# A change to a kernel

A Trainium2 kernel in Tile. Each change is traced through the code before it is run; then its result is given, and at the end why.

## The inputs

From the reference program:

~~~python
D_MODEL = 1024
BATCH = 1
SEQ = 1024
DEPTH = 2
GRID_W = 64
CTX_LEN = 256
HEAD_DIM = 64
RWKV_HEADS = 6
GQA_Q_HEADS = 6
GQA_KV_HEADS = 2
GQA_REP = GQA_Q_HEADS // GQA_KV_HEADS
NA_HEADS = 4
RWKV_W = RWKV_HEADS * HEAD_DIM
GQA_W = GQA_Q_HEADS * HEAD_DIM
GQA_KV_W = GQA_KV_HEADS * HEAD_DIM
NA_W = NA_HEADS * HEAD_DIM
D_MIX = RWKV_W + GQA_W + NA_W
DECAY_RANK = 32
ICLR_RANK = 32
RWKV_CONV_W = 3 * RWKV_W + 2 * DECAY_RANK + 2 * ICLR_RANK
RWKV_SPLIT = (RWKV_W, 2 * RWKV_W, 3 * RWKV_W, 3 * RWKV_W + 2 * DECAY_RANK)
_SPLIT_SIZES = (RWKV_CONV_W, RWKV_W, GQA_W, GQA_KV_W, GQA_KV_W, GQA_W, NA_W, NA_W, NA_W, NA_W)
D_IN = sum(_SPLIT_SIZES)
SPLIT_POINTS = tuple(int(s) for s in np.cumsum(_SPLIT_SIZES)[:-1])
Q_BLOCK = 128
NA_WIN_ROWS = 8
NA_WIN_COLS = 16
ROPE_THETA = 10000.0
DEEPNORM_ALPHA = (2 * DEPTH) ** 0.25
DEEPNORM_BETA = (8 * DEPTH) ** -0.25
LN_EPS = 1e-5
RMS_EPS = 1e-6
GN_EPS = 64e-5
kernel_name = 'hymba_style_rwkv7_gqa_natten_dit'
def setup_inputs(seed: int = 0) -> dict:
    key = jax.random.key(seed)
    ks = jax.random.split(key, 24)
    def n(k, shape):
        return jax.random.normal(k, shape, jnp.float32)
    inv_d = D_MODEL ** -0.5
    return {
        'x': n(ks[0], (BATCH, SEQ, D_MODEL)),
        'c': n(ks[1], (BATCH, D_MODEL)),
        'ctx': n(ks[2], (BATCH, CTX_LEN, D_MODEL)),
        'c_ctx': n(ks[3], (D_MODEL,)),
        'w_mod': n(ks[4], (DEPTH, D_MODEL, 3 * D_MODEL)) * (0.5 * inv_d),
        'b_mod': 0.01 * n(ks[5], (DEPTH, 3 * D_MODEL)),
        'w_in': n(ks[6], (DEPTH, D_MODEL, D_IN)) * inv_d,
        'w_out': n(ks[7], (DEPTH, D_MIX, D_MODEL)) * (DEEPNORM_BETA * D_MIX ** -0.5),
        'rwkv_conv': jnp.array([0.25, 0.5, 0.25], jnp.float32)[None, :, None]
                     + 0.05 * n(ks[8], (DEPTH, 3, RWKV_CONV_W)),
        'decay_w0': n(ks[9], (DEPTH, 2, RWKV_W)),
        'decay_w2': 0.1 * n(ks[10], (DEPTH, 2, DECAY_RANK, RWKV_W)),
        'iclr_a0': 0.5 * n(ks[11], (DEPTH, 2, RWKV_W)),
        'iclr_a2': 0.1 * n(ks[12], (DEPTH, 2, ICLR_RANK, RWKV_W)),
        'rwkv_k_k': 0.85 + 0.05 * n(ks[13], (DEPTH, RWKV_W)),
        'rwkv_k_a': 1.0 + 0.05 * n(ks[14], (DEPTH, RWKV_W)),
        'rwkv_r_k': 0.1 * n(ks[15], (DEPTH, RWKV_HEADS, HEAD_DIM)),
        'rwkv_gn_g': 1.0 + 0.05 * n(ks[16], (DEPTH, RWKV_W)),
        'rwkv_gn_b': 0.01 * n(ks[17], (DEPTH, RWKV_W)),
        'gqa_q_norm': 1.0 + 0.05 * n(ks[18], (DEPTH, HEAD_DIM)),
        'gqa_k_norm': 1.0 + 0.05 * n(ks[19], (DEPTH, HEAD_DIM)),
        'na_rpb': 0.1 * n(ks[20], (DEPTH, NA_HEADS, 2 * NA_WIN_ROWS - 1, 2 * NA_WIN_COLS - 1)),
        'ln_g': 1.0 + 0.05 * n(ks[21], (DEPTH, D_MODEL)),
        'ln_b': 0.01 * n(ks[22], (DEPTH, D_MODEL)),
    }
def setup_inputs(seed=0):
    import zlib
    import numpy as np
    out = dict(_drawn_inputs(seed))
    spreads = {}
    factors = {'ctx': 8.0,
     'c_ctx': 5.728,
     'b_mod': 8.0,
     'decay_w2': 8.0,
     'iclr_a0': 3.971,
     'iclr_a2': 4.967,
     'rwkv_k_k': 29.394,
     'rwkv_k_a': 8.0,
     'rwkv_r_k': 2.894,
     'rwkv_gn_g': 8.0,
     'rwkv_gn_b': 64.0,
     'gqa_q_norm': 8.0,
     'gqa_k_norm': 8.0,
     'na_rpb': 64.0,
     'ln_b': 3.888}
    for name, (base, spread) in spreads.items():
        noise = np.random.default_rng([zlib.crc32(name.encode()), seed]).standard_normal(out[name].shape)
        drawn = base * np.exp(spread * noise) if base else spread * noise
        out[name] = __import__('jax').numpy.asarray(drawn.astype(out[name].dtype))
    for name, factor in factors.items():
        out[name] = (out[name] * factor).astype(out[name].dtype)
    return out
~~~

## The kernel

This version passes the check below. Parts that the changes do not touch are left out, as marked.

~~~python
from contextlib import ExitStack
import numpy as np
import concourse.bass as bass
import concourse.tile as tile
from concourse import mybir
F32 = mybir.dt.float32
F32R = mybir.dt.float32r
AF = mybir.ActivationFunctionType
ALU = mybir.AluOpType
AX = mybir.AxisListType
PSUM = bass.MemoryType.PSUM
DRAM = bass.MemoryType.DRAM
D = 1024
T = 1280
TC = 256
TL = 1024
DEPTH = 2
# ... lines 18 to 27 left out
M_R, M_K, M_V, M_DA, M_RG = (0, 1, 2), (3, 4, 5), (6, 7, 8), 9, (10, 11, 12)
M_AQ, M_AK, M_AV, M_AG = (13, 14, 15), 16, 17, (18, 19, 20)
M_NQ, M_NK, M_NV, M_NG = (21, 22), (23, 24), (25, 26), (27, 28)
PC_W, PC_KK, PC_KA, PC_RK, PC_GG, PC_GB, PC_A0, PC_QN, PC_KN, PC_LG, PC_LB, NPC = (
    0, 30, 33, 36, 39, 42, 45, 51, 52, 53, 61, 69)
def body(tc, a):
    nc = tc.nc
    st = ExitStack()
    const = st.enter_context(tc.tile_pool(name="const", bufs=1))
# ... lines 37 to 44 left out
    pp = const.tile([128, DEPTH, NPC], F32, tag="pp", name="pp")
# ... lines 46 to 84 left out
    def mod_steps(groups, pool, psum, rowp, **kw):
        new = lambda: psum.tile([128, 512], F32, tag="pm", name="pm")
# ... lines 87 to 89 left out
        for i, (l, g, k) in enumerate(todo):
            if k == 0:
                pm = new()
# ... lines 93 to 101 left out
    gate_d = dt_("gate_d", [8, 128, T])
# ... lines 103 to 114 left out
    with tc.tile_pool(name="zt", bufs=1) as ztp:
# ... lines 116 to 119 left out
    def open_h(l):
        s1 = ExitStack()
        hp = s1.enter_context(tc.tile_pool(name=f"h{l}", bufs=1, side="right", reuse_waits="tile"))
# ... lines 123 to 132 left out
        eng.tensor_tensor(out=hlo[:, :, sl], in0=tmp, in1=hhi[:, :, sl], op=ALU.subtract)
    def layer_proj(l, hd, lay, mid):
        last = l == DEPTH - 1
        s1, hhi, hlo = hd
        sw = ExitStack()
        wps = [sw.enter_context(tc.tile_pool(name=f"w{l}", bufs=2, reuse_waits="tile"))]
        s2 = ExitStack()
        sp = s2.enter_context(tc.tile_pool(name=f"s{l}", bufs=2, reuse_waits="tile"))
        lay.update(lowrank(l, const, s2.enter_context(tc.tile_pool(name=f"aw{l}", bufs=1, reuse_waits="tile"))))
        aw = lay["aw"]
        op_ = s1.enter_context(tc.tile_pool(name=f"o{l}", bufs=2, side="right", reuse_waits="tile"))
# ... lines 144 to 164 left out
        def proj(m, evac, blocks=(0, 1, 2)):
# ... lines 166 to 168 left out
        def conv_raw():
# ... lines 170 to 172 left out
            def ev(b, ps):
                t0, n = GAP[b]
                nc.scalar.copy(raw[:, 1 + t0:1 + t0 + n], ps)
            return raw, ev
        def conv(m, raw, tag, blocks=(0, 1, 2)):
            o = sp.tile([128, 1281], F32, tag=tag, name=tag)
            c0, c1 = (0, 1281) if 0 in blocks else (257, 1281)
            w = [pp[:, l, PC_W + 10 * i + m:PC_W + 10 * i + m + 1] for i in range(3)]
            nc.vector.tensor_scalar(out=o[:, c0:c1], in0=raw[:, c0 + 1:c1 + 1], scalar1=w[1], scalar2=None, op0=ALU.mult)
            nc.vector.scalar_tensor_tensor(out=o[:, c0:c1], in0=raw[:, c0:c1], scalar=w[0], in1=o[:, c0:c1], op0=ALU.mult, op1=ALU.add)
            nc.vector.scalar_tensor_tensor(out=o[:, c0:c1], in0=raw[:, c0 + 2:c1 + 2], scalar=w[2], in1=o[:, c0:c1], op0=ALU.mult, op1=ALU.add)
            return o
        def conv_proj(m, tag, blocks=(0, 1, 2)):
            raw, ev = conv_raw()
            proj(m, ev, blocks)
            return conv(m, raw, tag, blocks)
        def spill(dst, src, blocks=(0, 1, 2)):
            if 0 in blocks:
                nc.sync.dma_start(out=dst[:, 0:TC], in_=src[:, 0:TC])
            nc.sync.dma_start(out=dst[:, TC:T], in_=src[:, 257:1281])
        blks = (1, 2) if last else (0, 1, 2)
# ... lines 194 to 202 left out
        for i in range(4):
# ... lines 204 to 206 left out
            if i < 2:
                d = sp.tile([98, T], F32R, tag="v", name="zstk")
                nc.vector.memset(stg[96:98, :], 1.0)
                nc.scalar.copy(d, stg[0:98, :])
            else:
                d = sp.tile([96, T], F32R, tag=f"astk{i}", name="astk", bufs=1)
                astk.append(d)
                nc.scalar.copy(d, stg[0:96, :])
            nc.vector.tensor_tensor(out=d[64:96, :], in0=stg[64:96, :], in1=d[64:96, :], op=ALU.subtract)
            if i < 2:
                nc.gpsimd.dma_start(out=zs_d[i], in_=d)
        for c in range(3):
            k = conv_proj(M_K[c], "k") if c else conv(M_K[0], first[1][2][0], "k")
            kkh = sp.tile([128, 1281], F32, tag="kkh", name="kkh", bufs=1)
            nc.scalar.activation(out=kkh, in_=k, func=AF.Square, scale=pp[:, l, PC_KK + c:PC_KK + c + 1])
            r = conv_proj(M_R[c], "r", blks)
            spill(rw_d[0, c], r, blks)
# ... lines 224 to 232 left out
            nc.vector.scalar_tensor_tensor(out=rv, in0=k, scalar=pp[:, l, PC_KK + c:PC_KK + c + 1], in1=rv, op0=ALU.mult, op1=ALU.mult)
# ... lines 234 to 236 left out
            for b in allb:
# ... lines 238 to 244 left out
                for d in range(2):
                    ps = pq.tile([128, 512], F32, tag="pq", name="psa")
                    nc.tensor.matmul(out=ps[:, :n], lhsT=aw[d][0:96, 128 * c:128 * c + 128], rhs=astk[d][:, u0:u0 + n], start=True, stop=True)
                    th = sp.tile([128, 512], F32, tag=f"th{d}", name="th")
                    nc.scalar.activation(out=th[:, :n], in_=ps[:, :n], func=AF.Tanh, scale=0.5, bias=dp[:, l, 6 + 3 * d + c:7 + 3 * d + c])
                    kd = sp.tile([128, 512], F32, tag=f"kd{d}", name="kd")
                    nc.gpsimd.tensor_tensor(out=kd[:, :n], in0=th[:, :n], in1=p2[:, :n], op=ALU.mult)
                    nc.gpsimd.tensor_tensor(out=kd[:, :n], in0=kd[:, :n], in1=p1[:, :n], op=ALU.add)
                    nc.vector.scalar_tensor_tensor(out=th[:, :n], in0=th[:, :n], scalar=1.0, in1=kkh[:, t0:t0 + n], op0=ALU.add, op1=ALU.mult)
                    nc.sync.dma_start(out=rw_d[2 + d, c, :, u0:u0 + n], in_=kd[:, :n])
                    nc.sync.dma_start(out=rw_d[4 + d, c, :, u0:u0 + n], in_=th[:, :n])
                    kds.append(kd)
                if b in blks:
                    nc.gpsimd.tensor_tensor(out=p1[:, :n], in0=kds[0][:, :n], in1=kds[1][:, :n], op=ALU.add)
                    nc.vector.scalar_tensor_tensor(out=p1[:, :n], in0=r[:, t0:t0 + n], scalar=pp[:, l, PC_RK + c:PC_RK + c + 1], in1=p1[:, :n], op0=ALU.mult, op1=ALU.mult)
                    bonus.append((b, p1))
            v = conv_proj(M_V[c], "v")
            for g in range(3):
                tts = range(4 * g, min(4 * g + 4, 10))
                pt = pq.tile([128, 4, 128], F32, tag="pq", name="pt")
                for j, tt in enumerate(tts):
                    c0 = 128 * tt + (1 if tt >= 2 else 0)
# ... lines 267 to 269 left out
                nc.scalar.copy(vt[:, :n, :], pt[:, :n, :])
# ... lines 271 to 280 left out
        s2.close()
        s3 = ExitStack()
        sp = s3.enter_context(tc.tile_pool(name=f"t{l}", bufs=2, reuse_waits="tile"))
        rope = []
        def qk_proj(m, gcol, e, sc, dst, blocks):
            raw = sp.tile([128, T], F32, tag="qr", name="qr")
            sq = sp.tile([128, T], F32, tag="sq", name="sq")
            lo = 0 if 0 in blocks else TC
# ... lines 289 to 292 left out
            proj(m, ev, blocks)
            for b in blocks:
# ... lines 295 to 310 left out
            nc.vector.tensor_tensor(out=raw[:, TC:], in0=raw[:, TC:], in1=rot, op=ALU.add)
            nc.sync.dma_start(out=dst[:, lo:], in_=raw[:, lo:])
        def n_proj(m, scale, dst, blocks):
# ... lines 314 to 318 left out
            proj(m, ev, blocks)
        def g_proj(m, dst, blocks):
            def ev(b, ps):
                t0, n = BLK[b]
                o = op_.tile([128, 512], F32, tag="o", name="o")
                nc.scalar.activation(out=o[:, :n], in_=ps, func=AF.Tanh, scale=0.5)
                nc.vector.scalar_tensor_tensor(out=o[:, :n], in0=o[:, :n], scalar=1.0, in1=ps, op0=ALU.add, op1=ALU.mult)
                nc.sync.dma_start(out=dst[:, t0:t0 + n], in_=o[:, :n])
            proj(m, ev, blocks)
        def pair(dst, i):
            return dst[2 * i:2 * i + 2].rearrange("h d t -> (h d) t")
        qk_proj(M_AK, pp[:, l, PC_KN:PC_KN + 1], 1, 1.0 / 64, pair(k_d, 0), allb)
        qk_proj(M_AQ[0], pp[:, l, PC_QN:PC_QN + 1], 0, 1.0, pair(q_d, 0), blks)
        wvh = sp.tile([128, KT, 384], F32R, tag="wvh", name="wvh", bufs=1)
        wvl = sp.tile([128, KT, 384], F32R, tag="wvl", name="wvl", bufs=1)
        for g in range(4):
            wf = wps[-1].tile([128, 2, 384], F32, tag="wf", name="wf", bufs=1)
            nc.sync.dma_start(out=wf, in_=a["wv"][l, :, 2 * g:2 * g + 2])
            nc.scalar.copy(wvh[:, 2 * g:2 * g + 2], wf)
            nc.gpsimd.tensor_tensor(out=wvl[:, 2 * g:2 * g + 2], in0=wf, in1=wvh[:, 2 * g:2 * g + 2], op=ALU.subtract)
        for i in (1, 2):
            qk_proj(M_AQ[i], pp[:, l, PC_QN:PC_QN + 1], 0, 1.0, pair(q_d, i), blks)
        for tt in range(10):
            tsl = slice(128 * tt, 128 * tt + 128)
            ps = pj.tile([128, 384], F32, tag="pj", name="pv")
            for k in range(KT):
                nc.tensor.matmul(out=ps, lhsT=hhi[:, k, tsl], rhs=wvh[:, k], start=(k == 0), stop=False)
                nc.tensor.matmul(out=ps, lhsT=hhi[:, k, tsl], rhs=wvl[:, k], start=False, stop=False)
                nc.tensor.matmul(out=ps, lhsT=hlo[:, k, tsl], rhs=wvh[:, k], start=False, stop=(k == KT - 1))
# ... lines 348 to 353 stand in the diff
        mid()
        wps.append(s1.enter_context(tc.tile_pool(name=f"v{l}", bufs=2, side="right", reuse_waits="tile")))
        for i, m in enumerate(M_NK):
# ... lines 357 to 364 stand in the diff
            wp = es.enter_context(tc.tile_pool(name="wm", bufs=16, reuse_waits="tile"))
            xp = es.enter_context(tc.tile_pool(name="xs", bufs=4, reuse_waits="tile"))
            pm = es.enter_context(tc.tile_pool(name="pm", bufs=2, space=PSUM))
            wts = list(mod_steps(((0, 1), (0, 0)), wp, pm, lambda: xp.tile([128, 512], F32, tag="ro", name="ro", bufs=2)))
            for b in range(5):
                x = xp.tile([128, KT, 256], F32, tag="x", name="x")
# ... lines 371 to 376 left out
    def lowrank(l, pool, apool):
        zw = [pool.tile([98, 384], F32R, tag=f"zw{d}", name=f"zw{d}") for d in range(2)]
        aw = [apool.tile([96, 384], F32R, tag=f"aw{d}", name=f"aw{d}") for d in range(2)]
        with tc.tile_pool(name=f"lr{l}", bufs=2) as lp:
            for dst, src, w0 in ((zw, "w2", 1), (aw, "a2", 0)):
                for d in range(2):
# ... lines 383 to 386 left out
                    nc.vector.tensor_tensor(out=dst[d][32:64, :], in0=s[32:64, :], in1=dst[d][32:64, :], op=ALU.subtract)
                    if w0:
                        for j in range(2):
                            nc.sync.dma_start(out=s[96 + j:97 + j, :], in_=a["w0"][l, d:d + 1])
                        nc.vector.tensor_copy(dst[d][96:98, :], s[96:98, :])
                        nc.vector.tensor_tensor(out=dst[d][96:98, :], in0=s[96:98, :], in1=dst[d][96:98, :], op=ALU.subtract)
# ... lines 393 to 396 left out
    NW = T // 128
# ... lines 398 to 401 left out
    def rwkv(l, lay):
        last = l == DEPTH - 1
        es = ExitStack()
        rp = es.enter_context(tc.tile_pool(name=f"rw{l}", bufs=1, reuse_waits="tile"))
        r2 = es.enter_context(tc.tile_pool(name=f"rx{l}", bufs=1, reuse_waits="tile"))
        pb = es.enter_context(tc.tile_pool(name=f"pb{l}", bufs=1, space=PSUM))
# ... lines 408 to 418 stand in the diff
        msk = rp.tile([128, 2, 64], F32, tag="msk", name="msk")
        nc.sync.dma_start(out=msk, in_=a["msk"])
        omk = rp.tile([128, 32], F32, tag="omk", name="omk")
        nc.sync.dma_start(out=omk, in_=a["omk"])
        mkl = rp.tile([128, 32], F32, tag="mkl", name="mkl")
        for d in range(2):
            for q in QSA[d]:
                nc.vector.tensor_copy(mkl[q:q + 32], msk[q:q + 32, d, 0:32])
        NG = 4
        G = [rp.tile([128, 4, 3, 2, 128], F32, tag=f"G{i}", name=f"G{i}") for i in range(NG)]
        for g in G:
            for p in range(2):
                o = slice(64 * p, 64 * p + 64)
                nc.vector.tensor_copy(g[o, :, :, p, 64:128],
                                      ident[o, 64 * p:64 * p + 64].unsqueeze(1).unsqueeze(1).to_broadcast([64, 4, 3, 64]))
                if last:
# ... lines 435 to 440 left out
        prep = {}
        pend = []
        def wave_pre(w):
            dc = r2.tile([128, 2, 4, 3], F32, tag="dc", name="dc", bufs=4)
            prep[w] = dict(dc=dc, d=[])
            for d in range(2):
                t0 = 128 * wave_block(w, d)
                need_r = not (last and t0 < TC)
                ld = {}
                for nm, ix in (("r", 0), ("kk", 1), ("kd", 2 + d), ("bd", 4 + d)):
                    if nm == "r" and not need_r:
                        continue
                    t = r2.tile([128, 3, 128], F32, tag="ld" + nm, name="ld" + nm, bufs=2 if nm in ("r", "kk") else 1)
                    nc.sync.dma_start(out=t, in_=rw_d[ix, :, :, t0:t0 + 128].rearrange("c p t -> p c t"))
                    ld[nm] = t
                ps = pa.tile([128, 384], F32, tag="pp", name="psz")
                zs = r2.tile([98, 128], F32R, tag="zs", name="zs", bufs=2)
                nc.gpsimd.dma_start(out=zs, in_=zs_d[d, :, t0:t0 + 128])
                nc.tensor.matmul(out=ps, lhsT=zs, rhs=zw[d], start=True, stop=True)
                th = r2.tile([128, 384], F32, tag="th", name="th")
                nc.scalar.activation(out=th, in_=ps, func=AF.Tanh, scale=0.5)
                nc.vector.tensor_scalar(out=th, in0=th, scalar1=1.0, scalar2=None, op0=ALU.add)
                cu = pa.tile([128, 3, 4, 32], F32, tag="pp", name="pcu")
                for c in range(3):
                    nc.tensor.matmul(out=cu[:, c], lhsT=th[:, 128 * c:128 * c + 128], rhs=tri[:, d], start=True, stop=True)
                lp = r2.tile([128, 3, 4, 33], F32, tag="lp", name="lp", bufs=2)
                iv = r2.tile([128, 3, 4, 32], F32, tag="iv", name="iv")
                o = 1 - d
                nc.gpsimd.memset(lp[:, :, :, 32 * d:32 * d + 1], 1.0)
                nc.scalar.activation(out=lp[:, :, :, o:o + 32], in_=cu, func=AF.Exp, scale=-0.5 * EM05)
                nc.scalar.activation(out=iv, in_=cu, func=AF.Exp, scale=0.5 * EM05)
                nc.vector.tensor_copy(dc[:, d], lp[:, :, :, 32 * o:32 * o + 1].rearrange("p c j o -> p (j o) c"))
                kb = r2.tile([128, 3, 4, 64], F32, tag="kb", name="kb", bufs=2)
                v4 = lambda t: t.rearrange("p c (j t) -> p c j t", t=32)
                nc.vector.tensor_tensor(out=kb[:, :, :, 32 * d:32 * d + 32], in0=v4(ld["kd"]), in1=iv, op=ALU.mult)
                nc.gpsimd.tensor_tensor(out=kb[:, :, :, 32 - 32 * d:64 - 32 * d], in0=v4(ld["bd"]), in1=iv, op=ALU.mult)
                nc.vector.tensor_tensor(out=v4(ld["kk"]), in0=v4(ld["kk"]), in1=lp[:, :, :, d:d + 32], op=ALU.mult)
                if need_r:
                    nc.gpsimd.tensor_tensor(out=v4(ld["r"]), in0=v4(ld["r"]), in1=lp[:, :, :, o:o + 32], op=ALU.mult)
                prep[w]["d"].append((kb, ld["kk"], ld.get("r")))
        def wave_low(w):
            ps = pa.tile([128, 4, 3, 32], F32, tag="pp", name="psl")
            for d in range(2):
                kb, kk, _ = prep[w]["d"][d]
                for j in range(4):
                    for c in range(3):
                        for p in range(2):
                            q = QSA[d][p]
                            rs_ = slice(64 * p, 64 * p + 64)
                            nc.tensor.matmul(out=ps[q:q + 32, j, c, :], lhsT=kb[rs_, c, j, 32 - 32 * d:64 - 32 * d], rhs=kk[rs_, c, 32 * j:32 * j + 32],
                                             start=True, stop=True, tile_position=(64 * p, q))
            low = r2.tile([128, 4, 3, 32], F32, tag="low", name="low")
            nc.vector.tensor_tensor(out=low, in0=ps, in1=mkl.unsqueeze(1).unsqueeze(1).to_broadcast([128, 4, 3, 32]), op=ALU.mult)
            nc.sync.dma_start(out=ls_d[w % 2], in_=low)
            prep[w]["low"] = low
            for d in range(2):
                for p in range(2):
                    q = QSA[d][p]
                    for b in range(2):
                        ln = 64 * d + 24 * (1 - p) + 12 * b
                        nc.sync.dma_start(out=lin[ln:ln + 12], in_=ls_d[w % 2, q + 16 * b:q + 16 * b + 16, :, :, 16 * b:16 * b + 16].rearrange("i j c t -> (j c) i t"))
        def wave_fill(w):
            prep[w]["g"] = []
            for d in range(2):
                kb, kk, r = prep[w]["d"][d]
                g = G[(2 * w + d) % NG]
# ... lines 507 to 513 stand in the diff
        def wave_gram(w):
            for d in range(2):
                g, kb = prep[w]["g"][d], prep[w]["d"][d][0]
                for j in range(4):
                    gt = pa.tile([128, 3, 128], F32, tag="pp", name="gt")
                    for c in range(3):
                        for p in range(2):
                            rs_ = slice(64 * p, 64 * p + 64)
# ... lines 522 to 535 stand in the diff
            e = r2.tile([128, 16, 16], F32, tag="e", name="e")
            nc.gpsimd.memset(e, 0.0)
            nc.gpsimd.memset(e.rearrange("p i t -> p (i t)")[:, 0:256:17], 1.0)
            tmp_ = r2.tile([128, 64], F32, tag="tmp", name="tmp")
            for j in range(15):
                n = 15 - j
                tmp = tmp_[:, 0:n * (j + 1)].rearrange("p (n k) -> p n k", k=j + 1)
                nc.vector.tensor_tensor(out=tmp, in0=nn[:, j + 1:, j:j + 1].to_broadcast([128, n, j + 1]),
                                        in1=e[:, j:j + 1, :j + 1].to_broadcast([128, n, j + 1]), op=ALU.mult)
                nc.vector.tensor_tensor(out=e[:, j + 1:, :j + 1], in0=e[:, j + 1:, :j + 1], in1=tmp, op=ALU.subtract)
            et = r2.tile([128, 16, 16], F32, tag="et", name="et")
# ... lines 547 to 551 left out
                        ln = 64 * d + 24 * (1 - p) + 12 * b
                        for ix, src in ((d, e), (1 - d, et)):
                            nc.sync.dma_start(
                                out=inv_d[w % 2, ix, q + 16 * b:q + 16 * b + 16, :, 16 * b:16 * b + 16].rearrange("i c t -> c i t"),
                                in_=src[ln:ln + 12])
            di = []
            for ix in range(2):
# ... lines 559 to 580 stand in the diff
            gs, dc, tt = pr["g"], pr["dc"], pr["tt"]
            yst = None
            if not (last and w < 2):
                yst = r2.tile([128, 4, 3, 64], F32, tag="yst", name="yst")
            for j in range(4):
                s = 4 * w + j
                x, xn = X[s % NX], X[(s + 1) % NX]
# ... lines 588 to 601 left out
                for f in pend:
                    f()
                pend.clear()
                rsb = r2.tile([128, 3, 64], F32, tag="rsb", name="rsb")
                nc.scalar.copy(rsb, rs)
                for c in range(3):
                    for d in range(2):
                        for p in range(2):
                            q = QSA[d][p]
                            nc.tensor.matmul(out=sa[q:q + 32, c, :], lhsT=tt[q:q + 32, jc[d], c, :], rhs=rsb[q:q + 32, c, :],
                                             start=True, stop=True, tile_position=(q, q))
                for d in range(2):
                    for p in range(2):
                        q = QSA[d][p]
                        eng = nc.scalar.copy if d == 0 else nc.vector.tensor_copy
                        eng(x[q:q + 32, d, :, p, :], sa[q:q + 32])
# ... lines 618 to 622 left out
                if s < 4 * NW - 1:
                    for p in range(2):
                        o = slice(64 * p, 64 * p + 64)
                        nc.vector.tensor_tensor(out=xn[o, :, :, p, :], in0=z[o], in1=dcj(dc[o, 0, j], j), op=ALU.mult)
                if yst is not None:
                    pend.append(lambda j=j, x=x, jc=jc: out_step(w, j, x, jc, gs, yst))
            for f in pend:
                f()
            pend.clear()
        def out_step(w, j, x, jc, gs, yst):
# ... lines 633 to 638 left out
            nc.scalar.copy(yst[:, j], y)
            if j == 3:
                for d in range(2):
                    for p in range(2):
                        q = QSA[d][p]
                        nc.sync.dma_start(out=y_d[d, 128 * w:128 * w + 128, :][:, 192 * p:192 * p + 192].rearrange("(j t) f -> t j f", t=32),
# ... lines 645 to 677 stand in the diff
            for j in range(4):
                st_ = (7 if b < 2 else 47) - 4 * b - j
                nc.sync.dma_start(out=hv(yb)[32 * j:32 * j + 32], in_=y_d[1, 32 * st_:32 * st_ + 32, :])
# ... lines 681 to 687 stand in the diff
            nc.scalar.activation(out=yb, in_=y, func=AF.Square)
            nc.vector.tensor_reduce(out=sm[:, 1], in_=yb, op=ALU.add, axis=AX.X)
            nc.vector.tensor_scalar(out=sm[:, 1], in0=sm[:, 1], scalar1=1.0 / 64, scalar2=GN_EPS, op0=ALU.mult, op1=ALU.add)
# ... lines 691 to 697 stand in the diff
                nc.scalar.activation(out=y.rearrange("p (c e) v -> p c (e v)", e=2)[:, c], in_=ps[:, c], func=AF.Identity,
                                     scale=pp[:, l, PC_GG + c:PC_GG + c + 1], bias=pp[:, l, PC_GB + c:PC_GB + c + 1])
            ybc = y.rearrange("p (c e) v -> p c (e v)", e=2)
# ... lines 701 to 706 stand in the diff
        es = ExitStack()
        kw = dict(side="right", reuse_waits="tile")
        ap1 = es.enter_context(tc.tile_pool(name=f"at{l}", bufs=1, **kw))
        ap2 = es.enter_context(tc.tile_pool(name=f"au{l}", bufs=2, **kw))
        pst = es.enter_context(tc.tile_pool(name=f"pst{l}", bufs=3, space=PSUM, side="right"))
        py = es.enter_context(tc.tile_pool(name=f"py{l}", bufs=1, space=PSUM, side="right"))
# ... lines 713 to 719 left out
        def load_k(h):
# ... lines 721 to 723 left out
            nc.scalar.copy(k1, sg_)
            nc.gpsimd.tensor_tensor(out=k2[0:64, :], in0=sg_[0:64, :], in1=k1[0:64, :], op=ALU.subtract)
            nc.vector.tensor_scalar(out=k2[64:65, :], in0=sg_[64:65, :], scalar1=0.0, scalar2=1.0, op0=ALU.mult, op1=ALU.add)
            return k1, k2
        def load_q(h):
# ... lines 729 to 731 left out
            nc.scalar.copy(q1[:, lo:], sg_[:, lo:])
            nc.scalar.copy(q2[0:64, lo:], q1[0:64, lo:])
            nc.gpsimd.tensor_tensor(out=q1[64:128, lo:], in0=sg_[64:128, lo:], in1=q1[64:128, lo:], op=ALU.subtract)
# ... lines 735 to 739 left out
        def pair_max(q, k, jobs, nq, bias):
            nm = ap2.tile([128, 8], F32, tag="nm", name="nm")
            for i, (q0, kts, mps) in enumerate(jobs):
                for qt in range(nq // 128):
# ... lines 744 to 746 left out
                    for n_, (c0, o, bcol) in enumerate(pcs):
                        sp_ = pst.tile([128, 512], F32, tag="st", name="sm")
                        nc.tensor.matmul(out=sp_[:, :o], lhsT=q[0][:, qc:qc + 128], rhs=k[0][:, c0:c0 + o], start=True, stop=True)
                        if bcol is None:
                            nc.vector.tensor_reduce(out=mx[:, n_:n_ + 1], in_=sp_[:, :o], op=ALU.max, axis=AX.X)
                        else:
                            jk = ap2.tile([128, 512], F32, tag="jk", name="jk", bufs=1)
                            nc.vector.tensor_tensor_reduce(out=jk[:, :o], in0=sp_[:, :o], in1=bias[0][:, bcol:bcol + o], scale=1.0, scalar=-3.0e38,
                                                           op0=ALU.add, op1=ALU.max, accum_out=mx[:, n_:n_ + 1])
# ... lines 756 to 758 left out
            for i, (q0, kts, mps) in enumerate(jobs):
# ... lines 760 to 762 left out
                nc.scalar.copy(q[1][64:65, q0:q0 + nq], mt[64:65, :nq])
                yield
        def pair_main(q, k, v, jobs, nq, och, bias):
            rl = ap2.tile([128, 512], F32, tag="rl", name="rl", bufs=1)
            gt = ap2.tile([128, 512], F32, tag="gt", name="gtl")
            ct, cr = divmod(och, 128)
            for i, (q0, _, _) in enumerate(jobs):
                nc.sync.dma_start(out=gt[64 * i:64 * i + 64, :nq], in_=gate_d[ct, cr:cr + 64, q0:q0 + nq])
# ... lines 771 to 776 left out
            def weigh():
                for i, kts, pt, f in todo:
                    for x_, (kc, bc) in enumerate(kts):
# ... lines 780 to 782 left out
            for g in range(0, nk, per):
                new = []
                for i, (q0, ktiles, _) in enumerate(jobs):
# ... lines 786 to 790 left out
                    for x_, (kc, bc) in enumerate(kts):
# ... lines 792 to 796 left out
                    if b0 is None:
                        nc.scalar.activation(out=pt[:, :w], in_=sp_[:, :w], func=AF.Exp)
                    else:
                        in1 = bias[1][:, b0:b0 + 4 * 64 + 2 * 64 * (len(kts) - 1)]
                        in1 = bass.AP(tensor=in1.tensor, offset=in1.offset, ap=[in1.ap[0], [128, len(kts)], [1, 256]])
                        nc.vector.tensor_tensor(out=pt[:, :w].rearrange("p (a b) -> p a b", b=256), in0=sp_[:, :w].rearrange("p (a b) -> p a b", b=256), in1=in1, op=ALU.add)
                        nc.scalar.activation(out=pt[:, :w], in_=pt[:, :w], func=AF.Exp)
                    eng = nc.vector if i else nc.gpsimd
                    if g == 0:
                        sums[i] = pt
                    else:
                        eng.tensor_tensor(out=acc[i][:, :w], in0=sums[i][:, :w], in1=pt[:, :w], op=ALU.add)
# ... lines 809 to 815 left out
            for i, (q0, ktiles, _) in enumerate(jobs):
# ... lines 817 to 821 left out
            nc.scalar.copy(ys[:, :nq], y[:, :nq])
            nc.scalar.copy(rl[:, :nq], ls[:, :nq])
            def inv(c):
                nc.vector.reciprocal(rl[:, c:c + 128], rl[:, c:c + 128])
            def fin():
                nc.gpsimd.tensor_tensor(out=ys[:, :nq], in0=ys[:, :nq], in1=gt[:, :nq], op=ALU.mult)
                nc.gpsimd.tensor_tensor(out=gt[:, :nq], in0=ys[:, :nq], in1=rl[:, :nq], op=ALU.mult)
                for i, (q0, _, _) in enumerate(jobs):
                    nc.sync.dma_start(out=yg_d[ct, cr:cr + 64, q0:q0 + nq], in_=gt[64 * i:64 * i + 64, :nq])
# ... lines 831 to 848 left out
        def heads():
            for h in range(6):
# ... lines 851 to 854 left out
                if not last:
                    yield q, k, v, ctx_jobs, 128, och, None
                yield q, k, v, [(TC + 512 * b, all_k, all_m) for b in range(2)], 512, och, None
            for h in range(4):
# ... lines 859 to 864 left out
                if not last:
# ... lines 866 to 871 left out
        while True:
            nxt = next(hs, None)
            mg = None
            npc = 0
            if nxt is not None:
                q, k, v, jobs, nq, och, bias = nxt
                mg = pair_max(q, k, jobs, nq, bias)
                npc = sum(len(j[2](t)) for j in jobs for t in range(nq // 128)) + 2
            if cur is not None:
# ... lines 881 to 884 left out
                for i, _ in enumerate(pair_main(*cur)):
# ... lines 886 to 888 left out
                    while mg is not None and done < npc * (i + 1) // nit:
                        next(mg, None)
                        done += 1
            if mg is not None:
                for _ in mg:
                    pass
            cur = nxt
            if cur is None:
                break
        for f in tail:
            f()
# ... lines 900 to 906 stand in the diff
            nc.sync.dma_start(out=wf, in_=a["wout"][l, m].rearrange("p (k c) -> p k c", k=KT))
            wh.append(w1.tile([128, KT, 128], F32R, tag=f"wh{m}", name="wh"))
            wl.append(w1.tile([128, KT, 128], F32R, tag=f"wl{m}", name="wl"))
            nc.scalar.copy(wh[m], wf)
            nc.gpsimd.tensor_tensor(out=wl[m], in0=wf, in1=wh[m], op=ALU.subtract)
        return w1, wh, wl
    def out_proj(l, es, ow, x_src, x_dst, hd):
        last = l == DEPTH - 1
# ... lines 915 to 917 left out
        def fetch(b, ys, ks):
            t0 = 256 * b
            for k in ks:
                yf = w3.tile([128, n], F32, tag="yf", name="yf", bufs=2)
                nc.sync.dma_start(out=yf, in_=yg_d[k, :, t0:t0 + n])
                yh = w3.tile([128, n], F32R, tag="yh", name="yh", bufs=NY)
                yl = w3.tile([128, n], F32R, tag="yl", name="yl", bufs=NY)
                nc.scalar.copy(yh, yf)
                nc.gpsimd.tensor_tensor(out=yl, in0=yf, in1=yh, op=ALU.subtract)
                ys.append((yh, yl))
        w3 = es.enter_context(tc.tile_pool(name=f"oy{l}", bufs=2, reuse_waits="tile"))
        order = [1, 4, 2, 3] + ([] if last else [0])
        ys = []
        fetch(order[0], ys, range(KT))
        w2 = es.enter_context(tc.tile_pool(name=f"ox{l}", bufs=2, reuse_waits="tile"))
        pl = es.enter_context(tc.tile_pool(name=f"ol{l}", bufs=1, space=PSUM))
        pj = es.enter_context(tc.tile_pool(name=f"oj{l}", bufs=7, space=PSUM))
# ... lines 935 to 948 left out
        def add(b, i, ps, s):
            j = 1 if b == 0 else 0
            for m in range(4 * i, 4 * i + 4):
                nc.vector.scalar_tensor_tensor(out=s[:, m], in0=ps[m % 4][:, :n], scalar=gm[:, m, j:j + 1], in1=s[:, m], op0=ALU.mult, op1=ALU.add)
        if not last:
            gb = w1.tile([128, 2, KT, 2], F32, tag="gb", name="gb")
            lg, lb = (pp[:, l, c:c + KT].unsqueeze(2).to_broadcast([128, KT, 2]) for c in (PC_LG, PC_LB))
# ... lines 956 to 958 left out
            nc.vector.tensor_tensor(out=gb[:, 1], in0=gb[:, 1], in1=sh, op=ALU.add)
        def norm(b, s):
            t0 = 256 * b
            sq = w2.tile([128, KT, n], F32, tag="sq", name="sq", bufs=1)
            mb = w2.tile([128, n], F32, tag="mb", name="mb")
            tot = w2.tile([128, n], F32, tag="tot", name="tot", bufs=1)
            def total(v):
                nc.vector.tensor_reduce(out=tot, in_=v.rearrange("p k t -> p t k"), op=ALU.add, axis=AX.X)
            total(s)
            yield
            pm = pl.tile([128, 2, n], F32, tag="pl", name="pm")
            nc.tensor.matmul(out=pm[:, 0], lhsT=ones, rhs=tot, start=True, stop=True)
            nc.scalar.activation(out=mb, in_=pm[:, 0], func=AF.Copy, scale=-1.0 / D)
            nc.vector.tensor_tensor(out=s, in0=s, in1=mb.unsqueeze(1).to_broadcast([128, KT, n]), op=ALU.add)
# ... lines 973 to 975 left out
            nc.tensor.matmul(out=pm[:, 1], lhsT=ones, rhs=tot, start=True, stop=True)
            nc.scalar.activation(out=mb, in_=pm[:, 1], func=AF.Sqrt, scale=1.0 / D, bias=eps[:, 3:4])
            nc.vector.reciprocal(mb, mb)
            for h_ in range(2):
                ks = slice(4 * h_, 4 * h_ + 4)
                nc.vector.tensor_tensor(out=s[:, ks], in0=s[:, ks], in1=mb.unsqueeze(1).to_broadcast([128, 4, n]), op=ALU.mult)
            if not last:
                j = 1 if b == 0 else 0
                make_h([(gb[:, 0, k, j:j + 1], gb[:, 1, k, j:j + 1]) for k in range(KT)], hd, b, s, sq, nc.vector)
            for m in range(8):
                nc.scalar.activation(out=s[:, m], in_=s[:, m], func=AF.Identity, scale=pp[:, l, PC_LG + m:PC_LG + m + 1], bias=pp[:, l, PC_LB + m:PC_LB + m + 1])
            o0 = t0 - TC if last else t0
# ... lines 988 to 990 left out
        for x_, b in enumerate(order):
# ... lines 992 to 995 left out
            for k, ps in enumerate(half(0, ys)):
                if k == 3:
                    next(nm, None)
            add(b, 0, ps, s)
            if nxt is not None:
                fetch(nxt, yn, range(0, NY - KT))
            for k, ps in enumerate(half(1, ys)):
                if k == 4:
                    next(nm, None)
                elif k == 3 and nxt is not None:
                    fetch(nxt, yn, range(NY - KT, NY - KT + 2))
                elif k == 5 and nxt is not None:
                    fetch(nxt, yn, range(NY - KT + 2, NY - KT + 4))
                elif k == 7 and nxt is not None:
                    fetch(nxt, yn, range(NY - KT + 4, KT))
            add(b, 1, ps, s)
# ... lines 1012 to 1016 left out
        es.close()
    hd = open_h(0)
    h_first(hd)
    for l in range(DEPTH):
        lay = {}
        layer_proj(l, hd, lay, lambda: rwkv(l, lay))
        attention(l)
        so = ExitStack()
        with ExitStack() as es:
            ow = out_weights(l, so, es)
            if l == 0:
                wp = es.enter_context(tc.tile_pool(name="wn", bufs=3, reuse_waits="tile"))
# ... lines 1029 to 1035 stand in the diff
def arrays(inp):
    f = np.ascontiguousarray
    x, ctx = np.asarray(inp["x"])[0], np.asarray(inp["ctx"])[0]
    o = {}
    xa = np.concatenate([ctx, x], 0).T
    o["xT"] = f(xa.reshape(KT, 128, T).transpose(1, 0, 2))
# ... lines 1042 to 1050 left out
    o["w0"], o["w2"], o["a2"] = (f(inp[n]) for n in ("decay_w0", "decay_w2", "iclr_a2"))
# ... lines 1052 to 1065 left out
    o["pp"] = f(np.concatenate(
# ... lines 1067 to 1077 left out
    o["msk"] = f(np.stack([np.tile(fw, (4, 1)), np.tile(bw, (4, 1))], 1).astype(np.float32))
    of, ob = (ii >= 16) & (t < 16), (ii < 16) & (t >= 16)
    o["omk"] = f(np.concatenate([ob, of, ob, of], 0).astype(np.float32))
# ... lines 1081 to 1113 left out
~~~

## The check

Each version is built for the chip and then run in the instruction-level simulator with its race detector on. The run must end, and the outputs must be finite and agree with the reference within bounds. A version can fail by a data race, a semaphore race, a deadlock, NaN or inf, wrong values, a read of memory that it has not written, or a refusal by the build. The simulator fills memory that was never written with NaN and refuses most reads of bytes that still belong to an earlier tile. Tile gives a tile its slot at its first write; tiles of one tag take their slots in the order in which the code first writes them, while other ready work may be reordered; a deadlock over slots is found when the kernel is built.

## Change 1, to the kernel above

~~~diff
--- before.py
+++ after.py
@@ -348,6 +348,8 @@
             o = op_.tile([128, 384], F32, tag="o", name="ov")
             nc.scalar.copy(o, ps)
             nc.sync.dma_start(out=v_d[tt], in_=o)
+        for i, m in enumerate(M_RG):
+            g_proj(m, gate_d[i], blks)
         s3.close()
         sw.close()
         sq_.close()
@@ -357,8 +359,8 @@
             n_proj(m, 1.0, pair(k_d, 1 + i), allb)
         for i, m in enumerate(M_NQ):
             n_proj(m, 0.125, pair(q_d, 3 + i), blks)
-        for i, m in enumerate(M_RG + M_AG + M_NG):
-            g_proj(m, gate_d[i], blks)
+        for i, m in enumerate(M_AG + M_NG):
+            g_proj(m, gate_d[3 + i], blks)
         s1.close()
     def h_first(hd):
         with ExitStack() as es:
@@ -408,11 +410,9 @@
         pa = es.enter_context(tc.tile_pool(name=f"pa{l}", bufs=2, space=PSUM))
         chs = pb.tile([128, 512], F32, tag="ch", name="ch")
         rs = sa = chs[:, 0:192].rearrange("p (c v) -> p c v", c=3)
-        ma = chs[:, 192:480].rearrange("p (j c t) -> p j c t", j=3, c=3)
         zt_ = pb.tile([128, 512], F32, tag="z", name="z")
         z = zt_[:, 0:384].rearrange("p (d c v) -> p d c v", d=2, c=3)
         y = zt_[:, 0:192].rearrange("p (c v) -> p c v", c=3)
-        mb = zt_[:, 384:480].rearrange("p (j c t) -> p j c t", j=1, c=3)
         zw = lay["zw"]
         tri = rp.tile([128, 2, 128], F32, tag="tri", name="tri")
         nc.sync.dma_start(out=tri, in_=a["tri"])
@@ -507,7 +507,7 @@
                 for p in range(2):
                     rs_ = slice(64 * p, 64 * p + 64)
                     gv = g[rs_, :, :, p, :].rearrange("q j c f -> q c j f")
-                    nc.vector.tensor_copy(gv[:, :, :, 0:32], kk[rs_].rearrange("p c (j t) -> p c j t", t=32))
+                    nc.gpsimd.tensor_copy(gv[:, :, :, 0:32], kk[rs_].rearrange("p c (j t) -> p c j t", t=32))
                     if r is not None:
                         nc.scalar.copy(gv[:, :, :, 32:64], r[rs_].rearrange("p c (j t) -> p c j t", t=32))
                 prep[w]["g"].append(g)
@@ -522,14 +522,14 @@
                             os_ = slice(64 - 64 * p, 128 - 64 * p)
                             nc.tensor.matmul(out=gt[os_, c, :], lhsT=kb[rs_, c, j, :], rhs=g[rs_, j, c, p, :],
                                              start=True, stop=True, tile_position=(64 * p, 64 - 64 * p))
-                    for p in range(2):
+                    for p, eng in ((0, nc.scalar.copy), (1, nc.scalar.copy)):
                         os_ = slice(64 - 64 * p, 128 - 64 * p)
-                        gd = g[os_, j, :, p, :]
-                        nc.vector.tensor_tensor(out=gd[:, :, 0:64], in0=gt[os_, :, 0:64],
-                                                in1=msk[os_, d].unsqueeze(1).to_broadcast([64, 3, 64]), op=ALU.mult)
-                        nc.scalar.copy(gd[:, :, 64:128], gt[os_, :, 64:128])
+                        eng(g[os_, j, :, p, :], gt[os_])
+                for p in range(2):
+                    os_ = slice(64 - 64 * p, 128 - 64 * p)
+                    gd = g[os_, :, :, p, 0:64]
+                    nc.gpsimd.tensor_tensor(out=gd, in0=gd, in1=msk[os_, d].unsqueeze(1).unsqueeze(1).to_broadcast([64, 4, 3, 64]), op=ALU.mult)
         def wave_inv(w):
-            low = prep[w]["low"]
             nn = r2.tile([128, 16, 16], F32, tag="nn", name="nn")
             nc.vector.tensor_copy(nn[0:64], lin[0:64].rearrange("p i t -> p t i"))
             nc.vector.tensor_copy(nn[64:128], lin[64:128])
@@ -559,22 +559,24 @@
                 t = r2.tile([128, 4, 3, 32], F32, tag=f"di{ix}", name=f"di{ix}")
                 nc.sync.dma_start(out=t.rearrange("p j c t -> p (j c) t"), in_=inv_d[w % 2, ix])
                 di.append(t)
+            prep[w]["di"] = di
+        def wave_merge(w):
+            low, di = prep[w]["low"], prep[w]["di"]
             po = r2.tile([128, 4, 3, 32], F32, tag="po", name="po", bufs=1)
             tt = r2.tile([128, 4, 3, 32], F32, tag="tt", name="tt", bufs=2)
             for lhs, rhs in ((None, di[0]), (po, di[1])):
+                mg = pa.tile([128, 4, 3, 32], F32, tag="pp", name="mg")
                 for j in range(4):
-                    pm = ma[:, j] if j < 3 else mb[:, 0]
                     for c in range(3):
                         for d in range(2):
                             for p in range(2):
                                 q = QSA[d][p]
-                                nc.tensor.matmul(out=pm[q:q + 32, c, :], lhsT=(low if lhs is None else lhs)[q:q + 32, j, c, :],
+                                nc.tensor.matmul(out=mg[q:q + 32, j, c, :], lhsT=(low if lhs is None else lhs)[q:q + 32, j, c, :],
                                                  rhs=rhs[q:q + 32, j, c, :], start=True, stop=True, tile_position=(q, q))
-                for m_, js, nj in ((ma, slice(0, 3), 3), (mb, slice(3, 4), 1)):
-                    if lhs is None:
-                        nc.vector.tensor_tensor(out=po[:, js], in0=m_, in1=omk.unsqueeze(1).unsqueeze(1).to_broadcast([128, nj, 3, 32]), op=ALU.mult)
-                    else:
-                        nc.vector.tensor_tensor(out=tt[:, js], in0=m_, in1=di[1][:, js], op=ALU.subtract)
+                if lhs is None:
+                    nc.vector.tensor_tensor(out=po, in0=mg, in1=omk.unsqueeze(1).unsqueeze(1).to_broadcast([128, 4, 3, 32]), op=ALU.mult)
+                else:
+                    nc.vector.tensor_tensor(out=tt, in0=mg, in1=di[1], op=ALU.subtract)
             prep[w]["tt"] = tt
         def wave_chain(w):
             pr = prep.pop(w)
@@ -645,33 +647,10 @@
                                           in_=yst[q:q + 32].rearrange("t j c v -> t j (c v)"))
         def dcj(v, j):
             return bass.AP(tensor=v.tensor, offset=v.offset, ap=[v.ap[0], [21 - 6 * j, 2], [1, 3], [0, 64]])
-        wave_pre(0)
-        wave_low(0)
-        wave_inv(0)
-        wave_fill(0)
-        wave_gram(0)
-        wave_pre(1)
-        wave_low(1)
-        for w in range(NW):
-            wave_chain(w)
-            if w + 1 < NW:
-                wave_inv(w + 1)
-                wave_fill(w + 1)
-                wave_gram(w + 1)
-            if w + 2 < NW:
-                wave_pre(w + 2)
-                wave_low(w + 2)
-        for f in pend:
-            f()
-        es.close()
-    def rwkv_out(l, es, blocks):
-        o2 = es.enter_context(tc.tile_pool(name=f"ro{l}", bufs=3, reuse_waits="tile"))
-        po = es.enter_context(tc.tile_pool(name=f"po{l}", bufs=2, space=PSUM))
-        for b in blocks:
-            y = o2.tile([128, 6, 64], F32, tag="yf", name="yf")
-            yb = o2.tile([128, 6, 64], F32, tag="yb", name="yb")
-            bv = o2.tile([128, 3, 128], F32, tag="bv", name="bv", bufs=2)
-            gt = o2.tile([128, 3, 128], F32, tag="go", name="go", bufs=2)
+        def out_block(b, odd):
+            t4 = ("ldkk", "ldr") + (("th", "iv") if odd else ("ldkd", "ldbd"))
+            y, yb = (r2.tile([128, 6, 64], F32, tag=t, name="yo", bufs=2) for t in t4[:2])
+            bv, gt = (r2.tile([128, 3, 128], F32, tag=t, name="go", bufs=1) for t in t4[2:])
             hv = lambda t: t.rearrange("p h v -> p (h v)")
             ts_ = slice(128 * b, 128 * b + 128)
             nc.sync.dma_start(out=hv(y), in_=y_d[0, ts_, :])
@@ -681,7 +660,7 @@
             nc.sync.dma_start(out=bv, in_=rw_d[6, :, :, ts_].rearrange("c p t -> p c t"))
             nc.sync.dma_start(out=gt, in_=gate_d[0:3, :, ts_].rearrange("c p t -> p c t"))
             nc.gpsimd.tensor_tensor(out=y, in0=y, in1=yb, op=ALU.add)
-            sm = o2.tile([128, 2, 6], F32, tag="sm", name="sm")
+            sm = r2.tile([128, 2, 6], F32, tag="sm", name="sm")
             nc.vector.tensor_reduce(out=sm[:, 0], in_=y, op=ALU.add, axis=AX.X)
             nc.vector.tensor_scalar(out=sm[:, 0], in0=sm[:, 0], scalar1=-1.0 / 64, scalar2=None, op0=ALU.mult)
             nc.vector.tensor_tensor(out=y, in0=y, in1=sm[:, 0].unsqueeze(2).to_broadcast([128, 6, 64]), op=ALU.add)
@@ -691,7 +670,7 @@
             nc.gpsimd.tensor_tensor(out=sm[:, 1], in0=sm[:, 1], in1=nhalf[:, 0:1].to_broadcast([128, 6]), op=ALU.pow)
             nc.vector.tensor_tensor(out=yb.rearrange("p (c e) v -> p e c v", e=2), in0=y.rearrange("p (e c) v -> p e c v", e=2),
                                     in1=sm[:, 1].rearrange("p (e c) -> p e c", e=2).unsqueeze(3).to_broadcast([128, 2, 3, 64]), op=ALU.mult)
-            ps = po.tile([128, 3, 128], F32, tag="ps", name="ps")
+            ps = pa.tile([128, 3, 128], F32, tag="pp", name="pso")
             for c in range(3):
                 nc.tensor.transpose(ps[:, c], hv(yb)[:, 128 * c:128 * c + 128], ident)
             for c in range(3):
@@ -701,6 +680,30 @@
             nc.gpsimd.tensor_tensor(out=ybc, in0=ybc, in1=bv, op=ALU.add)
             nc.vector.tensor_tensor(out=ybc, in0=ybc, in1=gt, op=ALU.mult)
             nc.sync.dma_start(out=yg_d[0:3, :, ts_].rearrange("c p t -> p c t"), in_=ybc)
+        wave_pre(0)
+        wave_low(0)
+        wave_inv(0)
+        wave_fill(0)
+        wave_gram(0)
+        wave_merge(0)
+        wave_pre(1)
+        wave_low(1)
+        for w in range(NW):
+            wave_chain(w)
+            if w + 1 < NW:
+                wave_inv(w + 1)
+                wave_fill(w + 1)
+                wave_gram(w + 1)
+            if w + 1 < NW:
+                wave_merge(w + 1)
+            if w + 2 < NW:
+                wave_pre(w + 2)
+                wave_low(w + 2)
+            for i, b in enumerate((w, 11 - w) if w > 5 else (0, 1) if w == 1 and not last else ()):
+                out_block(b, i)
+        for f in pend:
+            f()
+        es.close()
     def attention(l):
         last = l == DEPTH - 1
         lo = TC if last else 0
@@ -900,7 +903,7 @@
         es.close()
     def out_weights(l, es, est):
         w1 = es.enter_context(tc.tile_pool(name=f"ow{l}", bufs=1, reuse_waits="tile"))
-        w0 = est.enter_context(tc.tile_pool(name=f"of{l}", bufs=1, reuse_waits="tile"))
+        w0 = est.enter_context(tc.tile_pool(name=f"of{l}", bufs=4, reuse_waits="tile"))
         wh, wl = [], []
         for m in range(8):
             wf = w0.tile([128, KT, 128], F32, tag="wf", name="wf")
@@ -1029,7 +1032,6 @@
                 pm = es.enter_context(tc.tile_pool(name="pn", bufs=2, space=PSUM))
                 for _ in mod_steps(((0, 2), (1, 1), (1, 0), (1, 2)), wp, pm, lambda: wp.tile([128, 512], F32, tag="ro", name="ro", bufs=1)):
                     pass
-            rwkv_out(l, es, ([] if l else [0, 1]) + [5, 6, 4, 7, 3, 8, 2, 9])
         hd = None if l == DEPTH - 1 else open_h(l + 1)
         out_proj(l, so, ow, a["xT"] if l == 0 else x2_d, x2_d if l == 0 else a["out"], hd)
     st.close()
~~~

### Trace

1. Hunks in order.
- a. `g_proj` for `M_RG` moves ahead of `mid()`; it writes `gate_d[0:3]`, with tag "o" and `wps[-1]` = `w{l}`.
- b. The later loop writes `gate_d[3 + i]` for `M_AG + M_NG`.
- c. The views `ma` (in `chs`) and `mb` (in `zt_`) go.
- d. The `kk` copy into `G` moves from VectorE to GpSimd.
- e. `wave_gram`: both PSUM copies run on ScalarE, then a GpSimd mask in place on `g`.
- f. `wave_inv` splits; `wave_merge` takes `mg` [128,4,3,32] from `pa`, tag "pp".
- g. `rwkv_out` becomes `out_block` inside `rwkv`, on `r2` tags ldkk, ldr, th, iv, ldkd, ldbd, sm, and `pa` tag "pp".
- h. New wave schedule with `out_block` calls.
- i. Pool `of{l}` goes to `bufs=4`.
- j. The old `rwkv_out` call goes.

2. Hunks a, b. Old order: RG to 0–2, AG to 3–5, NG to 6–7. New: `M_RG` to `gate_d[0..2]`, then five entries to `gate_d[3..7]`, the same map inside `[8,128,T]`. The moved loop stands before `sw.close()` and `sq_.close()`, beside the `qk_proj` calls that use `proj`. `out_block` reads `gate_d[0:3, :, ts_]` inside `mid()`, after these writes in trace order. On the last layer `blks = (1, 2)` leaves out the context columns, and that layer's `out_block` blocks are b ≥ 2, tokens ≥ 256. The reads are covered.

3. Hunk d. `kk` and `g` are SBUF tiles, legal for GpSimd. Its neighbour: `nc.gpsimd.tensor_tensor(out=v4(ld["r"])...` touches another tile. The copy reads and writes the same partitions `rs_`. The dependency on the VectorE write to `ld["kk"]` is an ordinary tile edge.

4. Hunk e. Old: `gd[:, :, 0:64] = gt * msk`, `gd[:, :, 64:128] = gt`. New: `eng(g[os_, j, :, p, :], gt[os_])` copies [64,3,128], then `gd = g[os_, :, :, p, 0:64]` times `msk[os_, d]` broadcast to [64,4,3,64]. The arithmetic is the same. Does the copy disturb the `rhs`? The matmul reads `g[rs_, j, c, p, :]`, the copy writes `g[os_, j, :, p, :]`. For p=0 these are partitions 0–63 against 64–127, for p=1 the reverse, so the regions are disjoint and the identity block at `g[o, :, :, p, 64:128]` stays. The mask is traced after all four j. GpSimd touches only SBUF, and both inputs start at `os_`.

5. Hunks c, f. `mg` is 4·3·32·4 = 1536 bytes, within one 2 KiB bank, so tag "pp" does not grow. Each matmul has `start=True, stop=True` and writes `mg[q:q + 32, j, c, :]` with `tile_position=(q, q)`. The Trainium skill, "PSUM — Partial Sum Buffer", says `first_mm` clears bits over bank × quadrant and leaves the data, so the 12 (j, c) writes per quadrant keep their values. It also warns that different row tiles collide in one bank × quadrant. Here row tile q writes only quadrant q, and `mkl` is filled over `QSA[d]` as four 32-row blocks. All of `mg` is written before `po` or `tt` reads it. Slots: first `mg` is freed by the `po` multiply, second by the `tt` subtract; two slots suffice.

6. Lifetime of `low`. It is written in `wave_low(w+1)` and now read in `wave_merge(w+1)`. The next `low` (one slot) is written in `wave_low(w+2)`, traced after `wave_merge(w + 1)`. `di0`, `di1` are written in `wave_inv(w+1)` and read in the merge of the same trip. Neither is overwritten early.

7. Block schedule, NW = 1280/128 = 10. w=1, not last: blocks (0,1). w=6: (6,5); 7: (7,4); 8: (8,3); 9: (9,2). That is the old set. The backward read uses `st_ = (7 if b < 2 else 47) - 4 * b - j`. Block 0: 7..4, rows 128–255, wave 1. Block 1: 3..0, wave 0. Block 6: 23..20, wave 5. Block 5: 27..24, wave 6. Block 9: 11..8, wave 2. Block 2: 39..36, wave 9. The forward read `y_d[0, ts_]` is wave b ≤ w. `wave_chain(w)` drains `pend` at its end, so the j == 3 store of wave w is traced before `out_block`. On the last layer waves 0 and 1 have no `yst`; the lowest waves read are 2. Every read row has a writer.

8. Tag sizes. ldkk, ldr, ldkd, ldbd: [128,3,128] = 1536 bytes; th: 384·4 = 1536; iv: 3·4·32·4 = 1536. `y`, `yb` [128,6,64] and `bv`, `gt` [128,3,128] are 1536 each. `bufs=2` for ldkk/ldr and 1 for the rest match `wave_pre`. Only `sm` (48 bytes) is new.

9. Slots of ldkk (2). Who holds them when `out_block` asks? At w=1, layer 0: `wave_pre(3)` makes two ldkk tiles, d=0 and d=1, and stores them: `prep[w]["d"].append((kb, ld["kk"], ld.get("r")))`. `wave_low(3)` reads them. Their last reader is `wave_fill(3)`, `nc.gpsimd.tensor_copy(gv[:, :, :, 0:32], kk[rs_]...)`, traced at w=2. Between stand `out_block(0, 0)` and `out_block(1, 1)`, each asking one ldkk tile `y` and one ldr tile `yb`. Their first write comes after both wave-3 tiles took the two slots, so `y` needs a release by `wave_fill(3)`. ldr is the same, since `need_r` holds on layer 0.

10. Is that a cycle? `wave_fill(3)` writes `G[(6+d) % 4]` = G2, G3, last read by `wave_chain(1)`. It has no `pa` tile, so it can run ahead of the blocked load of `y`. That alone gives a delay, no cycle. The chain through "pp" must be followed. Order of first writes at w=1: psz, pcu (pre 3), psl (low 3), pso(0), pso(1), then at w=2 gt(3), mg(3). pso(0) needs `yb`, which needs `wave_fill(3)`. gt(3) needs fill(3) and comes after pso(1). Does fill(3) need anything after pso? Its inputs are `kk`, `r` of pre(3) and the G release from chain(1). None uses a later "pp" tile. `wave_chain(2)` uses `pb` views in the printed lines; lines 588–601, 618–622 and 633–638 are left out.

11. Single-slot tags. `bv` (ldkd) and `gt` (ldbd) for block 0 follow pre(3)'s d=1 tiles, whose readers are the `kb` multiplies inside pre(3). th and iv for block 1 are likewise consumed in pre(3). Next, pre(4) takes these tags after the blocks release them at `ybc + bv` and `ybc * gt`. These chains point one way.

12. After fill(3) frees two ldkk and two ldr slots: y(0), y(1), yb(0), yb(1) take them. pso(0) is released by the activations into `y`, pso(1) likewise, then gt(3) proceeds. `y` is freed by the store to `yg_d`. pre(4) then takes ldkk. At w=6 and 7 the same holds with fill(8) and fill(9), G(2w+d) of waves 6 and 7 already released. At w=8 `wave_fill(9)` precedes the blocks and no pre follows; at w=9 nothing holds the tags. The schedule needs later-traced work, fill(w+2), to run before earlier-traced blocks, which reordering of ready work permits.

13. Hunks i, j. `wf` is 8·128·4 = 4096 bytes; three more slots add 12 KiB. The removed `ro{l}` held 3·1536·2 + 2·1536·2 + sm ≈ 15.5 KiB in the same scope. The `po{l}` banks go too. `yg_d[0:3]` is now written in `rwkv`, before `out_proj` fetches it; attention writes other rows by `och`.

14. Weighing. Values, coverage and space close on printed lines. The riskiest new access is `y`/`yb` taking ldkk and ldr while wave w+2 holds both slots. It closes on `wave_fill`, whose inputs and G targets depend on nothing behind `out_block`, so no cycle is found. A slot deadlock at build remains possible through the `reuse_waits="tile"` pools or the unprinted chain lines. The forecast is a pass.

Verdict before the run: it passes the check (chance of passing: 62 in 100).

### Result

The version passed the check.

## Why change 1 passed

A near version produced NaN or inf:

~~~text
NonfiniteError: gate_d_92 has 49152 nan elements, 100%
~~~

From that version to this one:

~~~diff
--- before.py
+++ after.py
@@ -349,4 +349,6 @@
             nc.scalar.copy(o, ps)
             nc.sync.dma_start(out=v_d[tt], in_=o)
+        for i, m in enumerate(M_RG):
+            g_proj(m, gate_d[i], blks)
         s3.close()
         sw.close()
@@ -358,6 +360,6 @@
         for i, m in enumerate(M_NQ):
             n_proj(m, 0.125, pair(q_d, 3 + i), blks)
-        for i, m in enumerate(M_RG + M_AG + M_NG):
-            g_proj(m, gate_d[i], blks)
+        for i, m in enumerate(M_AG + M_NG):
+            g_proj(m, gate_d[3 + i], blks)
         s1.close()
     def h_first(hd):
@@ -458,5 +460,5 @@
                 th = r2.tile([128, 384], F32, tag="th", name="th")
                 nc.scalar.activation(out=th, in_=ps, func=AF.Tanh, scale=0.5)
-                nc.gpsimd.tensor_scalar(out=th, in0=th, scalar1=1.0, scalar2=None, op0=ALU.add)
+                nc.vector.tensor_scalar(out=th, in0=th, scalar1=1.0, scalar2=None, op0=ALU.add)
                 cu = pa.tile([128, 3, 4, 32], F32, tag="pp", name="pcu")
                 for c in range(3):
@@ -506,5 +508,5 @@
                     rs_ = slice(64 * p, 64 * p + 64)
                     gv = g[rs_, :, :, p, :].rearrange("q j c f -> q c j f")
-                    nc.vector.tensor_copy(gv[:, :, :, 0:32], kk[rs_].rearrange("p c (j t) -> p c j t", t=32))
+                    nc.gpsimd.tensor_copy(gv[:, :, :, 0:32], kk[rs_].rearrange("p c (j t) -> p c j t", t=32))
                     if r is not None:
                         nc.scalar.copy(gv[:, :, :, 32:64], r[rs_].rearrange("p c (j t) -> p c j t", t=32))
@@ -902,5 +904,5 @@
     def out_weights(l, es, est):
         w1 = es.enter_context(tc.tile_pool(name=f"ow{l}", bufs=1, reuse_waits="tile"))
-        w0 = est.enter_context(tc.tile_pool(name=f"of{l}", bufs=1, reuse_waits="tile"))
+        w0 = est.enter_context(tc.tile_pool(name=f"of{l}", bufs=4, reuse_waits="tile"))
         wh, wl = [], []
         for m in range(8):
~~~

The riskiest place is the moved read in `out_block`: `nc.sync.dma_start(out=gt, in_=gate_d[0:3, :, ts_]...)`. In the old kernel it stood in `rwkv_out`, called after `layer_proj` had run `g_proj` over `M_RG + M_AG + M_NG`. It now runs inside `rwkv`, which `layer_proj` calls as `mid()`.

The rule: a read of a DRAM tile such as `gate_d` needs a writer of those bytes earlier in the traced code. The order comes from the code, and the NaN fill of unwritten memory comes from the check. The lines that keep it right are `for i, m in enumerate(M_RG): g_proj(m, gate_d[i], blks)`, placed ahead of `mid()`, with the rest shifted to `gate_d[3 + i]`.

The near version lacks that loop and writes all of `gate_d` after `mid()`. Its message names `gate_d_92` with 49152 NaN elements, 100%. That is 3·128·128, the size of one `gate_d[0:3, :, ts_]` read. The message names no instruction; it is likely the first `out_block` load. On a chip the read would return stale bytes (not run).

On the last layer `blks = (1, 2)` skips columns 0–255, and only blocks 2 to 9 are read. Since a slot cycle would stop the build, the pass shows that `y` and `yb` sharing ldkk and ldr forms none. It settles nothing about the chip.

The trace in hindsight. Step 2 decided it: it set the `M_RG` writes before the `gate_d[0:3, :, ts_]` read inside `mid()` and checked the last layer's blocks. Step 14 ranked the ldkk and ldr slots above this read as the riskiest access; the near run failed on `gate_d`.

One figure in step 13 is false: 3·1536·2 + 2·1536·2 + 3·48 is 15,504 bytes, about 15.1 KiB, not 15.5 KiB. That still exceeds the 12 KiB added, so the step's comparison holds. The result settles the doubt of steps 9 to 12 and 14: the build found no slot deadlock.

Steps 2 (`proj`, `BLK`, `sq_`), 5 (the values of `QSA`), 10 (the chain's PSUM tiles) and 13 (the attention rows by `och`) rested on left-out lines. Step 13 set the `of{l}` growth only against the removed `ro{l}`, with no total.

To carry over. When a stage moves earlier, here into a callback such as `mid()`, list every DRAM tile it reads and find, for each slice, a writer that the code traces before the new call site, layer by layer.
